# A change to a kernel

A Trainium2 kernel in Tile. Each change is traced through the code before it is run; then its result is given, and at the end why.

## The inputs

From the reference program:

~~~python
D_MODEL = 2048
BATCH = 1
SEQ = 256
DEPTH = 1
CTX_LEN = 256
GRID_W = 64
RW_HEAD = 64
RW_WIDTH = D_MODEL // 2
RW_HEADS = RW_WIDTH // RW_HEAD
DECAY_LORA = 64
AAA_LORA = 64
CONV_W = 3
GN_EPS = 64e-5
MLA_HEADS = 8
QK_NOPE = 128
QK_ROPE = 64
QK_DIM = QK_NOPE + QK_ROPE
V_HEAD = 128
MLA_WIDTH = MLA_HEADS * V_HEAD
Q_LORA = 512
KV_LORA = 256
ROPE_BASE = 10000.0
Q_BLOCK = 128
EPS = 1e-6
IN_WIDTHS = (3 * RW_WIDTH,
             RW_WIDTH,
             2 * DECAY_LORA,
             2 * AAA_LORA,
             Q_LORA,
             KV_LORA,
             QK_ROPE,
             MLA_WIDTH,
             2 * D_MODEL)
IN_WIDTH = sum(IN_WIDTHS)
kernel_name = "hybrid_rwkv7_mla_prefix_dit_block"
f32 = jnp.float32
_drawn_inputs = setup_inputs
def setup_inputs(seed: int = 0) -> dict:
    key = jax.random.key(seed)
    ks = iter(jax.random.split(key, 32))
    nrm = lambda shape, s: jax.random.normal(next(ks), shape, f32) * s
    D = D_MODEL
    conv_centre = jnp.array([0.0, 1.0, 0.0], f32)[None, :, None]
    return {
        "x": nrm((BATCH, SEQ, D), 1.0),
        "c": nrm((BATCH, D), 1.0),
        "ctx": nrm((BATCH, CTX_LEN, D), 1.0),
        "c_ctx": nrm((D,), 1.0),
        "norm_w": 1.0 + nrm((DEPTH, D), 0.05),
        "w_mod": nrm((DEPTH, D, 3 * D), 0.5 * D ** -0.5),
        "b_mod": nrm((DEPTH, 3 * D), 0.01),
        "w_in": nrm((DEPTH, D, IN_WIDTH), D ** -0.5),
        "conv_rkv": conv_centre + nrm((DEPTH, CONV_W, 3 * RW_WIDTH), 0.2),
        "w0": jax.random.uniform(next(ks), (DEPTH, 2, RW_WIDTH), f32, -4.0, 1.0),
        "w_decay_up": nrm((DEPTH, 2, DECAY_LORA, RW_WIDTH), 0.1 * DECAY_LORA ** -0.5),
        "a0": nrm((DEPTH, 2, RW_WIDTH), 0.5),
        "w_a_up": nrm((DEPTH, 2, AAA_LORA, RW_WIDTH), 0.5 * AAA_LORA ** -0.5),
        "k_k": 0.85 + nrm((DEPTH, RW_WIDTH), 0.05),
        "k_a": 1.0 + nrm((DEPTH, RW_WIDTH), 0.05),
        "r_k": nrm((DEPTH, RW_HEADS, RW_HEAD), 0.1),
        "ln_x_w": 1.0 + nrm((DEPTH, RW_WIDTH), 0.05),
        "ln_x_b": nrm((DEPTH, RW_WIDTH), 0.01),
        "q_norm_w": 1.0 + nrm((DEPTH, Q_LORA), 0.05),
        "w_uq": nrm((DEPTH, Q_LORA, MLA_HEADS * QK_DIM), Q_LORA ** -0.5),
        "kv_norm_w": 1.0 + nrm((DEPTH, KV_LORA), 0.05),
        "w_ukv": nrm((DEPTH, KV_LORA, MLA_HEADS * (QK_NOPE + V_HEAD)), KV_LORA ** -0.5),
        "q_gain": 1.0 + nrm((DEPTH, QK_DIM), 0.05),
        "k_gain": 1.0 + nrm((DEPTH, QK_DIM), 0.05),
        "w_branch_rwkv": nrm((DEPTH, RW_WIDTH, D), RW_WIDTH ** -0.5),
        "w_branch_mla": nrm((DEPTH, MLA_WIDTH, D), MLA_WIDTH ** -0.5),
        "w_out": nrm((DEPTH, D, D), D ** -0.5),
    }
def setup_inputs(seed=0):
    import zlib
    import numpy as np
    out = dict(_drawn_inputs(seed))
    spreads = {}
    factors = {'c_ctx': 2.721,
     'norm_w': 3.056,
     'b_mod': 6.903,
     'w_decay_up': 64.0,
     'k_k': 200.0,
     'k_a': 5.99,
     'ln_x_w': 189.801,
     'ln_x_b': 200.0,
     'q_norm_w': 33.243,
     'w_uq': 6.361,
     'kv_norm_w': 34.882,
     'q_gain': 34.015,
     'k_gain': 34.458}
    for name, (base, spread) in spreads.items():
        noise = np.random.default_rng([zlib.crc32(name.encode()), seed]).standard_normal(out[name].shape)
        drawn = base * np.exp(spread * noise) if base else spread * noise
        out[name] = __import__('jax').numpy.asarray(drawn.astype(out[name].dtype))
    for name, factor in factors.items():
        out[name] = (out[name] * factor).astype(out[name].dtype)
    return out
~~~

## The kernel

This version passes the check below. Parts that the changes do not touch are left out, as marked.

~~~python
import math
from contextlib import ExitStack
import concourse.bass as bass
import concourse.tile as tile
from concourse import mybir
from concourse._compat import with_exitstack
F32 = mybir.dt.float32
F32R = mybir.dt.float32r
I32 = mybir.dt.int32
AF = mybir.ActivationFunctionType
ALU = mybir.AluOpType
AX = mybir.AxisListType
P = 128
D = 2048
KT = D // P
T = 256
TT = 2 * T
NPAIR = 8
CH = 64
NCK = TT // CH
NU = NCK
C0 = math.exp(-0.5)
MAGIC = float(0x5F3759DF)
QK_SCALE = 192.0 ** -0.5
_CW = [("ident", 128), ("ones", 128), ("tri", 130), ("mq", 128), ("mr", 128),
       ("z16", 128), ("z32", 128), ("bones", 128), ("hsel", 2),
       ("hmean", 2), ("sel2", 2), ("cos", 64), ("sin", 64)]
CO = {}
# ... lines 29 to 32 left out
NCONST = _o
_VW = [("norm", 16), ("bsh", 16), ("bsc", 16), ("bg", 16), ("cr", 24), ("ck", 24), ("cv", 24),
       ("a0", 16), ("kk", 8), ("ka", 8), ("rk", 8), ("lnw", 8), ("lnb", 8),
       ("qn", 4), ("kvn", 2), ("qg", 1), ("kg", 1), ("c", 32)]
VO = {}
# ... lines 38 to 41 left out
NVEC = _o
NSP = 3
LAG = 2
ORD2 = ''
NS1 = 0
NWM = 11
PRE = 1
LW = 1
NW = 3
MGN = [5, 3, 3, 3, 3, 3, 3, 8]
BGU = 1.2
BGM = 1.0
BG0 = 20
M1 = 20
FPB = 1
HP = 500
HS = 1
PB = 1
PF = 1
TLS = False
ORD1 = 'PAD'
ENG = {'P': mybir.EngineType.PE, 'A': mybir.EngineType.Activation, 'D': mybir.EngineType.DVE, 'S': mybir.EngineType.SP}
@with_exitstack
# ... lines 65 to 84 left out
):
    nc = tc.nc
    V, S, E = nc.vector, nc.scalar, nc.tensor
    PSUM = bass.MemoryType.PSUM
    cst = ctx.enter_context(tc.tile_pool(name="cst", bufs=1))
    wp = ctx.enter_context(tc.tile_pool(name="wp", bufs=2))
    dram = ctx.enter_context(tc.tile_pool(name="dram", bufs=2, space=bass.MemoryType.DRAM))
    cc = cst.tile([P, NCONST], F32, name="cc")
    vv = cst.tile([P, NVEC], F32, name="vv")
    nc.sync.dma_start(vv, vecs)
    nc.sync.dma_start(cc, consts)
    def con(name):
        o, w = CO[name]
        return cc[:, o:o + w]
    def vec(name, i, n=1):
        o, w = VO[name]
        return vv[:, o + i:o + i + n]
    ident = con("ident")
    dv = cst.tile([P, 48], F32, name="dv")
# ... lines 104 to 107 left out
    hmh = cst.tile([P, KT, TT], F32R, name="hmh")
    hml = cst.tile([P, KT, TT], F32R, name="hml")
    wdT = cst.tile([65, 2, TT], F32, name="wdT")
    adT = cst.tile([P, TT], F32, name="adT")
    V.memset(wdT[64:65], 1.0)
    ssil = cst.tile([P, KT, 32], F32, name="ssil")
    def rsqrt(pool, out_ap, x, n, tag="rs"):
        y = pool.tile([P, n], F32, name="rs_y", tag=tag + "_y")
        z = pool.tile([P, n], F32, name="rs_z", tag=tag + "_z")
        V.tensor_scalar(z.bitcast(I32), x.bitcast(I32), 1, None, ALU.arith_shift_right)
        V.tensor_scalar(y.bitcast(I32), z.bitcast(I32), -1.0, MAGIC, ALU.mult, ALU.add)
        for i in range(3):
            V.scalar_tensor_tensor(z, y, -0.5, y, ALU.mult, ALU.mult)
            V.tensor_tensor(z, z, x, ALU.mult)
            V.scalar_tensor_tensor(out_ap if i == 2 else y, z, 1.5, y, ALU.add, ALU.mult)
    def split(src, n, hi, lo):
        S.copy(hi, src)
        V.tensor_tensor(lo, src, hi.bitcast(F32), ALU.subtract)
    def weights(src, n, pool=wp, bufs=NSP):
        w = wp.tile([P, n], F32, name="w", tag="w", bufs=NW)
        nc.sync.dma_start(w, src)
        for i in range(2):
            h = pool.tile([P, n // 2], F32R, name="wh", tag="wh", bufs=bufs)
            l = pool.tile([P, n // 2], F32R, name="wl", tag="wl", bufs=bufs)
            with tc.high_priority(HP):
                split(w[:, n // 2 * i:n // 2 * i + n // 2], n // 2, h, l)
            yield h, l
    def mm3(ps, ah, al, bh, bl, start, stop):
        E.matmul(ps, lhsT=ah, rhs=bh, start=start, stop=False)
        E.matmul(ps, lhsT=ah, rhs=bl, start=False, stop=False)
        E.matmul(ps, lhsT=al, rhs=bh, start=False, stop=stop)
    def conv(dst, ps, taps, j, n):
        S.activation(dst, ps, AF.Copy, scale=vec(taps, 8 + j))
        d3 = dst.rearrange("p (n t) -> p n t", t=T)
        p3 = ps.rearrange("p (n t) -> p n t", t=T)
        V.scalar_tensor_tensor(d3[:, :, 1:T], p3[:, :, 0:T - 1], vec(taps, j), d3[:, :, 1:T], ALU.mult, ALU.add)
        V.scalar_tensor_tensor(d3[:, :, 0:T - 1], p3[:, :, 1:T], vec(taps, 16 + j), d3[:, :, 0:T - 1], ALU.mult, ALU.add)
    ckv = {}
    cvs = ExitStack()
    cvp = cvs.enter_context(tc.tile_pool(name="cvp", bufs=2))
    with tc.tile_pool(name="p1", bufs=2) as p1, tc.tile_pool(name="pp1", bufs=1, space=PSUM) as pp1:
        cv2 = vec("c", 0, 32)
        st = p1.tile([P, 32], F32, name="st", bufs=1)
        S.activation(st, cv2, AF.Tanh, scale=0.5)
# ... lines 152 to 155 left out
        def mod_a(k):
            pm = pp1.tile([P, 512], F32, name="pm", tag="m", bufs=2)
            for r in range(4):
                wm = p1.tile([P, 4, 256], F32, name="wm", tag="wm", bufs=NWM)
                nc.sync.dma_start(wm, w_mod_ss[k][:, 4 * r:4 * r + 4])
                for g in range(4):
                    E.matmul(pm[32 * g:32 * g + 32, 0:256], lhsT=ssil[:, 4 * r + g], rhs=wm[:, g],
                             start=r == 0, stop=r == 3, tile_position=(0, 32 * g))
            part = p1.tile([P, 256], F32, name="part", tag="part")
            S.copy(part, pm[:, 0:256])
            pms[k], parts[k] = pm, part
        def mod_b(k):
            pm, part = pms.pop(k), parts.pop(k)
            for i in range(2):
                E.matmul(pm[:, 256 + 2 * i:258 + 2 * i], lhsT=part[:, 128 * i:128 * i + 128], rhs=con("sel2"),
                         start=True, stop=True)
            mod = p1.tile([P, 4], F32, name="mod", tag="mod", bufs=4)
            V.tensor_scalar(mod[:, 0:2], pm[:, 256:258], vec("bsh", k), None, ALU.add)
            V.tensor_scalar(mod[:, 2:4], pm[:, 258:260], vec("bsc", k), 1.0, ALU.add, ALU.add)
            V.tensor_scalar(mod[:, 2:4], mod[:, 2:4], vec("norm", k), None, ALU.mult)
            mods[k] = mod
# ... lines 177 to 179 left out
        xT = p1.tile([P, KT, TT], F32, name="xT", bufs=1)
        for q in range(4):
            nc.sync.dma_start(xT[:, 4 * q:4 * q + 4], xcT[:, 4 * q:4 * q + 4])
        pst = pp1.tile([P, TT], F32, name="pst", tag="a3")
        for k in range(KT):
            sq = p1.tile([P, TT], F32, name="sq", tag="sq", bufs=4)
# ... lines 186 to 192 left out
        sqs = p1.tile([P, TT], F32, name="sqs", tag="sq", bufs=4)
        S.copy(sqs, pst)
        pst = pp1.tile([P, TT], F32, name="pst", tag="a4")
        for i in range(4):
            E.matmul(pst[:, 2 * i:2 * i + 2], lhsT=sqs[:, 128 * i:128 * i + 128], rhs=con("ones")[:, 0:2], start=True, stop=True)
        ms = p1.tile([P, 8], F32, name="ms", bufs=1)
        V.tensor_scalar(ms, pst[:, 0:8], 1.0 / (32 * D), 1e-6, ALU.mult, ALU.add)
        rms = p1.tile([P, 8], F32, name="rms", bufs=1)
        rsqrt(p1, rms, ms, 8)
        pst = pp1.tile([P, TT], F32, name="pst", tag="a5")
        for i in range(4):
            dg = p1.tile([P, P], F32, name="dg")
            V.tensor_scalar(dg, ident, rms[:, 2 * i:2 * i + 1], None, ALU.mult)
            E.matmul(pst[:, 128 * i:128 * i + 128], lhsT=con("ones"), rhs=dg, start=True, stop=True)
        rsb = p1.tile([P, TT], F32, name="rsb", bufs=1)
        S.copy(rsb, pst)
        acc = [pp1.tile([P, TT], F32, name=f"a{i}", tag=f"a{i}") for i in range(6)]
        wks = {}
        def first(k, half):
            wh, wl = wks[k][half]
            for i in range(3 * half, 3 * half + 3):
                cs = slice(128 * (i % 3), 128 * (i % 3) + 128)
                mm3(acc[i], wh[:, cs], wl[:, cs], hmh[:, k], hml[:, k], k == 0, k == KT - 1)
        with (tc.manual_schedule(engines={ENG[c] for c in ORD1}) if ORD1 else ExitStack()):
            for k in range(KT + LAG):
# ... lines 218 to 223 left out
                if k < KT:
# ... lines 225 to 227 left out
                    hx = p1.tile([P, TT], F32, name="hx", tag="hx")
# ... lines 229 to 238 left out
        for p in range(2):
            ck = cvp.tile([P, TT], F32, name="ck", tag="ck")
            conv(ck, acc[2 + 2 * p], "ck", p, 2)
            cv = cvp.tile([P, TT], F32, name="cv", tag="cv")
            conv(cv, acc[3 + 2 * p], "cv", p, 2)
            ckv[p] = (ck, cv)
    pp = ctx.enter_context(tc.tile_pool(name="pp", bufs=2, space=PSUM))
    def proj_g(tile_i, n):
        ps = pp.tile([P, 512], F32, name="acc", tag="acc", bufs=2)
        for q in range(2):
            for i, (wh, wl) in enumerate(weights(w_proj[tile_i, q], 1024)):
                for k in range(4):
                    cs = slice(128 * k, 128 * k + 128)
                    kk = 8 * q + 4 * i + k
                    mm3(ps[:, 0:n], wh[:, cs], wl[:, cs], hmh[:, kk, 0:n], hml[:, kk, 0:n], kk == 0, kk == KT - 1)
                    if n > T or k % 2:
                        yield
        return ps[:, 0:n]
    def whole(g):
        while True:
            try:
                next(g)
            except StopIteration as e:
                return e.value
    def proj(tile_i, n):
        return whole(proj_g(tile_i, n))
    gT = cst.tile([P, KT], F32, name="gT")
    def gate_g(j):
        pm = pp.tile([P, 512], F32, name="acc", tag="acc", bufs=2)
        for q in range(2):
            wg = wp.tile([P, 8, P], F32, name="w", tag="w", bufs=NW)
            nc.sync.dma_start(wg, w_mod_g[j, q])
            for k in range(8):
                g = k % 4
                E.matmul(pm[32 * g:32 * g + 32, 0:P], lhsT=ssil[:, 8 * q + k], rhs=wg[:, k],
                         start=q == 0 and k < 4, stop=q == 1 and k >= 4, tile_position=(0, 32 * g))
            yield
        part = wp.tile([P, P], F32, name="gpart", bufs=1)
        S.copy(part, pm[:, 0:P])
        E.matmul(pm[:, 256:258], lhsT=part, rhs=con("sel2"), start=True, stop=True)
        V.tensor_scalar(gT[:, j:j + 1], pm[:, 256:257], vec("bg", j), None, ALU.add)
    dr1 = ctx.enter_context(tc.tile_pool(name="dr1", bufs=1, space=bass.MemoryType.DRAM))
    thd = dr1.tile([2 * KT, P, T], F32, name="thd")
    def merge_gate_g(i):
        ps = yield from proj_g(40 + i, T)
        th = wp.tile([P, T], F32, name="th", tag="th", bufs=2)
        S.activation(th, ps, AF.Tanh, scale=0.5)
        nc.sync.dma_start(thd[i], th)
    zmd = dr1.tile([8, P, T], F32, name="zmd")
    kvd = dr1.tile([P, 2, TT], F32, name="kvd")
    qdd = dr1.tile([P, 4, T], F32, name="qdd")
    krd = dr1.tile([64, TT], F32, name="krd")
    def zm_g(i):
        ps = yield from proj_g(16 + i, T)
        th = wp.tile([P, T], F32, name="th", tag="th", bufs=2)
        S.activation(th, ps, AF.Tanh, scale=0.5)
        V.scalar_tensor_tensor(th, th, 1.0, ps, ALU.add, ALU.mult)
        nc.sync.dma_start(zmd[i], th)
        done.add(("zm", i))
    done = set()
    def spill(dst, ps):
        th = wp.tile([P, T], F32, name="th", tag="th", bufs=2)
        t = th[0:dst.shape[0]]
        S.copy(t, ps)
        nc.sync.dma_start(dst, t)
    def kv_g(i):
        ps = yield from proj_g(76 + i, TT)
        for j in range(2):
            spill(kvd[:, i, T * j:T * j + T], ps[:, T * j:T * j + T])
    def q_g(i):
        spill(qdd[:, i], (yield from proj_g(72 + i, T)))
        done.add(("q", i))
    def kr_g():
        ps = pp.tile([P, 512], F32, name="acc", tag="acc", bufs=2)
        for i, (wh, wl) in enumerate(weights(w_kr, 1024)):
            for k in range(8):
                cs = slice(64 * k, 64 * k + 64)
                kk = 8 * i + k
                mm3(ps[0:64], wh[:, cs], wl[:, cs], hmh[:, kk], hml[:, kk], kk == 0, kk == KT - 1)
                yield
        for j in range(2):
            spill(krd[:, T * j:T * j + T], ps[0:64, T * j:T * j + T])
    def run(g, n=1):
        for _ in range(n):
            if g is not None and next(g, "end") == "end":
                return None
        return g
    def silu_gate(dst, ps, tmp):
        S.activation(tmp, ps, AF.Tanh, scale=0.5)
        V.scalar_tensor_tensor(dst, tmp, 1.0, ps, ALU.add, ALU.mult)
    orwd = dr1.tile([P, 8, T], F32, name="orwd")
    with tc.tile_pool(name="rw", bufs=1) as rw:
        WTs = []
        for i in range(2):
            WTs.append(rw.tile([P, 2, NU, CH], F32, name=f"WT{i}"))
            V.memset(WTs[i], 0.0)
        def mask(n):
            return con(n).rearrange("p (d t) -> p d t", d=2)
        mq, mr, z16, z32 = mask("mq"), mask("mr"), mask("z16"), mask("z32")
        hss = [slice(0, 64), slice(64, 128)]
        def t2(name):
            return rw.tile([P, 512], F32, name=name, tag="t2", bufs=3)
        def t1(name):
            return rw.tile([P, 256], F32, name=name, tag="t1", bufs=1)
        def t3(name):
            return rw.tile([P, 512], F32, name=name, tag="t3", bufs=3)
        def f1(name):
            return rw.tile([P, 256], F32, name=name, tag="f1", bufs=2)
        def wk():
            return pp.tile([P, 512], F32, name="wk", tag="wk", bufs=2)
        def lvp():
            return pp.tile([P, 512], F32, name="lv", tag="lv", bufs=2)
        def chp():
            return pp.tile([P, 512], F32, name="chp", tag="ch", bufs=2)
        def v4(t):
            return t.rearrange("p (d c t) -> p d c t", d=2, c=4)
        def u4(t):
            return t.rearrange("p (d c) t -> p d c t", d=2)
        ES = 264
        def ecols(t, o0, o1):
            st = ES + o1 - o0
            return t[:, o0:o0 + 2 * st].rearrange("p (d x) -> p d x", d=2)[:, :, 0:260].rearrange(
                "p d (c t) -> p d c t", t=65)[:, :, :, 0:64]
        crs, gzs, kks, bons, halves = {}, {}, {}, {}, {}
        def bg_k(p):
            ck = cvp.tile([P, TT], F32, name="ck", tag="ck")
            conv(ck, (yield from proj_g(3 * 8 + p, TT)), "ck", p, 2)
            cv = cvp.tile([P, TT], F32, name="cv", tag="cv")
            conv(cv, (yield from proj_g(4 * 8 + p, TT)), "cv", p, 2)
            ckv[p] = (ck, cv)
        def bg_r(p):
            cr = rw.tile([P, T], F32, name="cr", bufs=2)
            conv(cr, (yield from proj_g(p, T)), "cr", p, 1)
            crs[p] = cr
        def bg_z(p):
            gz = rw.tile([P, T], F32, name="gz", bufs=2)
            ps = yield from proj_g(8 + p, T)
            silu_gate(gz, ps, rw.tile([P, T], F32, name="gzt"))
            gzs[p] = gz
        def unit_keys(p):
            ck, cv = ckv[p]
            sq = t2("sq")
            S.activation(sq, ck, AF.Square, scale=vec("kk", p))
            ps = wk()
            for i in range(4):
                E.matmul(ps[:, 2 * i:2 * i + 2], lhsT=sq[:, 128 * i:128 * i + 128], rhs=con("hsel"), start=True, stop=True)
            nrm = rw.tile([P, 8], F32, name="nrm")
            V.tensor_scalar(nrm, ps[:, 0:8], 1e-12, None, ALU.add)
            rn = rw.tile([P, 8], F32, name="rn")
            rsqrt(rw, rn, nrm, 8)
            rnb = t2("rnb")
            V.tensor_copy(rnb.rearrange("p (a c) -> p a c", c=CH), rn.unsqueeze(2).to_broadcast([P, 8, CH]))
            yield
            ps = wk()
            for i in range(4):
                E.transpose(ps[:, 128 * i:128 * i + 128], rnb[:, 128 * i:128 * i + 128], ident)
            kk = rw.tile([P, TT], F32, name="kk")
            V.scalar_tensor_tensor(kk, ck, vec("kk", p), ps, ALU.mult, ALU.mult)
            kks[p] = kk
        def front(h):
            p, lat = h // 2, h % 2
            if not lat:
                yield from unit_keys(p)
                yield
            ck, cv = ckv[p]
            kk, cr = kks[p], crs.get(p)
            t0 = 0 if lat else T
            WT = WTs[lat]
            ts = slice(t0, t0 + T)
            wu = rw.tile([65, 2, P], F32, name="wu", tag="wu")
            au = rw.tile([P, 2, P], F32, name="au", tag="au")
            nc.sync.dma_start(wu, wup[p])
            nc.sync.dma_start(au, aup[p])
            def dirs(ap):
                return ap.rearrange("p (c t) -> p c t", t=CH).unsqueeze(1).to_broadcast([P, 2, 4, CH])
# ... lines 414 to 421 left out
            yield
# ... lines 423 to 432 left out
            yield
            Ep = rw.tile([P, 2 * ES + 8], F32, name="Ep")
            En = rw.tile([P, 2 * ES + 8], F32, name="En")
            for d in range(2):
# ... lines 437 to 443 left out
                yield
# ... lines 445 to 447 left out
            Q = rw.tile([P, 2, 4, na, CH], F32, name="QR" if lat else "Qc")
# ... lines 449 to 452 left out
            BK = rw.tile([P, 8, 2, CH], F32, name="BK")
            BK5 = BK.rearrange("p (d c) a t -> p d c a t", d=2)
            for g in range(2):
# ... lines 456 to 458 left out
                V.tensor_tensor(BK5[hs, :, :, 1 - g], v4(km)[hs], ecols(En, 1, 0)[hs], ALU.mult)
            if lat:
                V.tensor_tensor(Q[:, :, :, 1], dirs(cr), ecols(Ep, 1, 0), ALU.mult)
            AQ = rw.tile([P, 2, 8, CH], F32, name="AQ", bufs=2)
            AQd = AQ.rearrange("p h (d c) t -> p h d c t", d=2)
            AR = rw.tile([P, 2, 2, 4, CH], F32, name="AR") if lat else None
            nb = 4 // na
            for cp in range(na):
                for g in range(2):
# ... lines 468 to 474 left out
                    V.tensor_tensor(AQd[:, g, :, cs], pv[:, :, :, 0], mq.unsqueeze(2).to_broadcast([P, 2, nb, CH]), ALU.mult)
                    if lat:
                        V.tensor_tensor(AR[:, g, :, cs], pv[:, :, :, 1], mr.unsqueeze(2).to_broadcast([P, 2, nb, CH]), ALU.mult)
                    yield
            dl = dram.tile([8, 8, 16, 16], F32, name="dl", tag="dl")
# ... lines 480 to 483 left out
            ln = rw.tile([64, 16, 16], F32, name="ln", tag="ln")
            nc.sync.dma_start(ln.rearrange("p r c -> p (r c)"), dl.rearrange("u h r c -> (u h) (r c)"))
            with tc.high_priority(HS):
                X = rw.tile([64, 16, 16], F32, name="X")
                V.tensor_copy(X[0:32], ln[0:32])
                V.tensor_copy(X[32:64], ln[32:64].rearrange("p r c -> p c r"))
                pr = rw.tile([64, 16, 16], F32, name="pr", tag="ln")
# ... lines 491 to 496 left out
                wt = rw.tile([64, 2, 16, 16], F32, name="wt")
                XT = X.rearrange("p r c -> p c r")
# ... lines 499 to 502 left out
            dw = dram.tile([2, 8, 8, 16, 16], F32, name="dw", tag="dw")
            nc.sync.dma_start(dw.rearrange("w u h r c -> (u h) w (r c)"), wt.rearrange("p w r c -> p w (r c)"))
            WTu = WT.rearrange("p w u t -> p (w u) t")
# ... lines 506 to 510 left out
            rho = rw.tile([P, 10], F32, name="rho", bufs=2)
# ... lines 512 to 519 left out
            if lat:
# ... lines 521 to 523 left out
                ps = wk()
                E.matmul(ps[:, 0:T], lhsT=con("bones"), rhs=kms, start=True, stop=True)
                bon = rw.tile([P, T], F32, name="bon", bufs=2)
                V.tensor_tensor(bon, cv[:, 0:T], ps[:, 0:T], ALU.mult)
                bons[p] = bon
                yield
            UV = rw.tile([P, 2, 8, CH], F32, name="UV", bufs=2)
# ... lines 531 to 535 left out
            for g in range(2):
                dst = hss[1 - g]
                for b in range(2):
                    src = pv[hss[b], :, 64 * g:64 * g + 64].unsqueeze(1).to_broadcast([64, 2, 2, CH])
                    if b == 0:
                        S.copy(UV6[dst, g, :, :, b], src)
                    else:
                        V.tensor_copy(UV6[dst, g, :, :, b], src)
            yield
            BKT = rw.tile([P, 8, P], F32, name="BKT", bufs=2)
            for i in range(2):
# ... lines 547 to 550 left out
                yield
            halves[h] = (Q, AQ, AR, UV, BKT, rho)
        state = {}
        def back(h):
            p, lat = h // 2, h % 2
            Q, AQ, AR, UV, BKT, rho = halves.pop(h)
            WT = WTs[lat]
            def lev(fn):
                ps = lvp()
                for u in range(8):
                    for g in range(2):
                        fn(ps[hss[g], 64 * u:64 * u + 64], hss[g], g, u)
                return v4(ps)
            def msk(z):
                return z.unsqueeze(2).to_broadcast([P, 2, 4, CH])
            def blk(t, hs, u):
                return t[hs, 64 * u:64 * u + 64]
            Z = t3("Z")
            ps = lev(lambda o, hs, g, u: E.matmul(o, lhsT=AQ[hs, g, u], rhs=WT[hs, 1, u], start=True, stop=True))
            V.tensor_tensor(v4(Z), ps, msk(z16), ALU.mult)
            yield
            AV = rw.tile([P, 8, CH], F32, name="AV")
            ps = lvp()
            for u in range(8):
                for g in range(2):
                    E.matmul(ps[hss[g], 64 * u:64 * u + 64], lhsT=AQ[hss[1 - g], g, u], rhs=UV[hss[1 - g], g, u],
                             start=True, stop=True)
            S.copy(u4(AV), v4(ps))
            yield
            T1 = t3("T1")
            ps = lev(lambda o, hs, g, u: E.matmul(o, lhsT=WT[hs, 0, u], rhs=blk(Z, hs, u), start=True, stop=True))
            V.tensor_tensor(v4(T1), u4(WT[:, 1]), ps, ALU.add)
            yield
            W1 = t3("W1")
            ps = lev(lambda o, hs, g, u: E.matmul(o, lhsT=blk(Z, hs, u), rhs=WT[hs, 0, u], start=True, stop=True))
            V.tensor_tensor(v4(W1), u4(WT[:, 0]), ps, ALU.add)
            yield
# ... lines 588 to 590 left out
            yield
            W2 = rw.tile([P, 8, CH], F32, name="W2", bufs=2)
            ps = lev(lambda o, hs, g, u: E.matmul(o, lhsT=blk(Z2, hs, u), rhs=blk(W1, hs, u), start=True, stop=True))
            V.tensor_tensor(u4(W2), v4(W1), ps, ALU.add)
            yield
            M = state.get(p)
            if lat:
                Y = rw.tile([P, 8, CH], F32, name="Y")
                Ml = rw.tile([P, P], F32, name="Mn", tag="Mn", bufs=2)
# ... lines 600 to 602 left out
                M = Ml
            for s in range(4):
# ... lines 605 to 609 left out
                if M is not None and not last:
                    Mr = rw.tile([P, P], F32, name="Mr")
# ... lines 612 to 614 left out
                xs = rw.tile([P, 2, CH], F32, name="xs", bufs=2)
                if M is None:
                    V.tensor_copy(xs, AV[:, usl])
                else:
# ... lines 619 to 624 left out
                    yield
# ... lines 626 to 636 left out
                yield
                if not last:
# ... lines 639 to 643 left out
                    Mn = rw.tile([P, P], F32, name="Mn", tag="Mn", bufs=2)
# ... lines 645 to 660 left out
                if not last:
                    M = Mn
                yield
            state[p] = M
            if not lat:
                return
            y = f1("y")
            V.tensor_tensor(y.rearrange("p (c t) -> p c t", t=CH), Y[:, 0:4], Y[:, 4:8], ALU.add)
            ps = chp()
            E.matmul(ps[:, 0:T], lhsT=con("bones"), rhs=y, start=True, stop=True)
            V.scalar_tensor_tensor(y, ps[:, 0:T], -1.0 / CH, y, ALU.mult, ALU.add)
            ysq = f1("ysq")
            S.activation(ysq, y, AF.Square)
            yield
# ... lines 675 to 677 left out
            va = rw.tile([P, 4], F32, name="va")
            V.tensor_scalar(va, ps[:, 0:4], 64e-5, None, ALU.add)
            rv = rw.tile([P, 4], F32, name="rv")
# ... lines 681 to 683 left out
            yield
# ... lines 685 to 692 left out
            yield
        def background():
            yield from bg_r(0)
            yield from bg_z(0)
            for p in range(NPAIR):
                if p + 1 < NPAIR:
                    if p + 1 not in ckv:
                        yield from bg_k(p + 1)
                    yield from bg_r(p + 1)
                    yield from bg_z(p + 1)
                yield from gate_g(2 * p)
                yield from gate_g(2 * p + 1)
                for _ in range(MGN[p]):
                    if extra:
                        yield from extra.pop(0)
            while extra:
                yield from extra.pop(0)
        extra = [merge_gate_g(i) for i in range(M1)] + [kv_g(i) for i in range(2)] + [kr_g()] + \
            [q_g(i) for i in range(4)] + [zm_g(i) for i in range(8)] + [merge_gate_g(i) for i in range(M1, 2 * KT)]
        bg = background()
        ord2 = ExitStack()
        if ORD2:
            ord2.enter_context(tc.manual_schedule(engines={ENG[c] for c in ORD2}))
        due = 0.0
        for h in range(2 * NPAIR + 1):
            p = h // 2
            if h < 2 * NPAIR:
                while p not in ckv or (h % 2 and p not in crs):
                    next(bg)
            f = front(h) if h < 2 * NPAIR else None
            b = back(h - 1) if h else None
            while f is not None or b is not None:
                with tc.high_priority(PB):
                    b = run(b)
                with tc.high_priority(PF):
                    f = run(f, FPB)
                due += BGU
                while due >= 1:
                    due -= 1
                    next(bg, None)
        ord2.close()
        while ("q", 3) not in done:
            next(bg)
    cvs.close()
    late = ctx.enter_context(tc.tile_pool(name="late", bufs=1))
    obh = {1: late.tile([P, 8, T], F32R, name="obh1")}
    obl = {1: late.tile([P, 8, T], F32R, name="obl1")}
    with tc.tile_pool(name="ml", bufs=2) as ml:
        gb = ml.tile([P, 128], F32, name="gb", bufs=1)
# ... lines 742 to 746 left out
        def wk():
            return pp.tile([P, 512], F32, name="wk", tag="wk", bufs=2)
        def big():
            return pp.tile([P, 512], F32, name="lv", tag="lv", bufs=2)
        def sco():
            return pp.tile([P, 512], F32, name="chp", tag="ch", bufs=2)
        def rope(dst, src, i, nh):
            s4 = src.rearrange("p n (h a f) -> p n h a f", h=2, a=2)
            d4 = dst.rearrange("p n (h a f) -> p n h a f", h=2, a=2)
            tm = ml.tile([P, 2, 2, 2, 16], F32, name="ropet", tag="ropet")
            c_, s_ = cos3[:, i], sin3[:, i]
            for n in range(nh):
                for a in range(2):
                    V.tensor_tensor(tm[:, n, :, a], s4[:, n, :, 1 - a], s_, ALU.mult)
                    V.tensor_tensor(d4[:, n, :, a], s4[:, n, :, a], c_, ALU.mult)
                V.tensor_tensor(d4[:, n, :, 0], d4[:, n, :, 0], tm[:, n, :, 0], ALU.subtract)
                V.tensor_tensor(d4[:, n, :, 1], d4[:, n, :, 1], tm[:, n, :, 1], ALU.add)
        ss = ml.tile([P, 16], F32, name="ss", bufs=1)
        rs = ml.tile([P, 8], F32, name="rs", bufs=1)
        rs2 = ml.tile([P, 8], F32, name="rs2", bufs=1)
        junk = ml.tile([P, 192], F32, name="junk", bufs=1)
        kr = ml.tile([P, 4, 64], F32, name="kr", bufs=1)
        krr = ml.tile([P, 2, 64], F32, name="krr", bufs=1)
        kvh = ml.tile([P, 2, TT], F32R, name="kvh", bufs=1)
        kvl = ml.tile([P, 2, TT], F32R, name="kvl", bufs=1)
        qnh = ml.tile([P, 4, T], F32R, name="qnh", bufs=1)
        qnl = ml.tile([P, 4, T], F32R, name="qnl", bufs=1)
        def down():
            kvr = ml.tile([P, 2, TT], F32, name="kvr", tag="raw")
            nc.sync.dma_start(kvr, kvd)
            krw = ml.tile([64, TT], F32, name="krw", bufs=1)
            nc.sync.dma_start(krw, krd)
            qdr = ml.tile([P, 4, T], F32, name="qdr", tag="raw")
            nc.sync.dma_start(qdr, qdd)
            pss = wk()
            for k in range(2):
                sq = ml.tile([P, TT], F32, name="sq", tag="Pm")
# ... lines 784 to 787 left out
            sq = ml.tile([P, TT], F32, name="sq", tag="Pm")
# ... lines 789 to 792 left out
            for j in range(2):
                sq = ml.tile([P, 2, T], F32, name="sq", tag="Pm")
# ... lines 795 to 800 left out
            st = ml.tile([P, 40], F32, name="st", bufs=1)
# ... lines 802 to 827 left out
        def up(hp):
# ... lines 829 to 836 left out
            qf = ml.tile([P, 2, 2, 192], F32, name="qf", bufs=1)
            sq = ml.tile([P, 16], F32, name="sqs")
# ... lines 839 to 843 left out
            vf = ml.tile([P, 4, 2, 128], F32, name="vf")
            kf = ml.tile([P, 4, 2, 128], F32, name="kf", bufs=1)
# ... lines 846 to 860 left out
            rq = ml.tile([P, 12], F32, name="rq")
            rsqrt(ml, rq, sq[:, 0:12], 12)
            rk = ml.tile([P, 8], F32, name="rk")
# ... lines 864 to 867 left out
            qT = ml.tile([P, 2, T], F32, name="qT")
            qrT = ml.tile([P, T], F32, name="qrT")
            qr = ml.tile([P, 2, 2, 64], F32, name="qr")
            qg = ml.tile([P, 2, 2, 64], F32, name="qgt", bufs=1)
# ... lines 872 to 884 left out
            kT = ml.tile([P, 2, TT], F32, name="kT")
            krT = ml.tile([P, TT], F32, name="krT")
            krh = ml.tile([P, 4, 2, 64], F32, name="krh", bufs=1)
# ... lines 888 to 903 left out
        def attend(hp):
            qT, qrT, kT, krT, vf, rq = ups.pop(hp)
            for h in range(2):
                hh = 2 * hp + h
                gm = ml.tile([P, T], F32, name="gm")
# ... lines 909 to 912 left out
                PT = ml.tile([P, 4, T], F32, name="PT")
                pend = []
                for i in range(2):
# ... lines 916 to 920 left out
                    st = ml.tile([P, 4], F32, name="sm")
                    V.tensor_reduce(st[:, 0:1], psc, AX.X, ALU.max)
                    V.scalar_tensor_tensor(st[:, 1:2], st[:, 0:1], -1.0, sc, ALU.mult, ALU.mult)
                    Pm = ml.tile([P, TT], F32, name="Pm", tag="Pm")
# ... lines 925 to 939 left out
                og = ml.tile([P, T], F32, name="og")
# ... lines 941 to 943 left out
        due = 0.0
# ... lines 945 to 954 left out
    mg = ctx.enter_context(tc.tile_pool(name="mg", bufs=2))
    obh[0] = mg.tile([P, 8, T], F32R, name="obh0", bufs=1)
    obl[0] = mg.tile([P, 8, T], F32R, name="obl0", bufs=1)
    orw = mg.tile([P, 8, T], F32, name="orw", bufs=1)
# ... lines 959 to 962 left out
    for _ in bg:
        pass
    mh = mg.tile([P, KT, T], F32R, name="mh", bufs=1)
    ml_ = mg.tile([P, KT, T], F32R, name="mlo", bufs=1)
    for j in range(KT):
        tm = []
        for b in range(2):
            th = mg.tile([P, T], F32, name=f"gth{b}")
            nc.sync.dma_start(th, thd[16 * b + j])
            ps = pp.tile([P, 512], F32, name="chp", tag="ch", bufs=2)
# ... lines 973 to 976 left out
            t = mg.tile([P, T], F32, name=f"gt{b}")
# ... lines 978 to 982 left out
    for cb in range(4):
        cs = slice(512 * cb, 512 * cb + 512)
        pg = pp.tile([P, 512], F32, name="wk", tag="wk", bufs=2)
        for j in range(4):
            dg = mg.tile([P, P], F32, name="dg")
            V.tensor_scalar(dg, ident, gT[:, 4 * cb + j:4 * cb + j + 1], None, ALU.mult)
            E.matmul(pg[:, 128 * j:128 * j + 128], lhsT=con("ones"), rhs=dg, start=True, stop=True)
        gx = mg.tile([P, 512], F32, name="gx", bufs=1)
        S.copy(gx, pg)
        tg = ("ch", "lv")[cb % 2]
        po = [pp.tile([P, 512], F32, name=tg, tag=tg, bufs=2) for i in range(2)]
# ... lines 994 to 999 left out
        for i in range(2):
            xr = mg.tile([P, 512], F32, name="xr")
            nc.sync.dma_start(xr, xn[128 * i:128 * i + 128, cs])
            o = mg.tile([P, 512], F32, name="o")
# ... lines 1004 to 1006 left out
def _constants():
# ... lines 1008 to 1017 left out
    S, Tq = s[:, None], s[None, :]
    two = lambda a, b: np.tile(np.concatenate([a, b], 1).astype(f), (2, 1))
# ... lines 1020 to 1041 left out
    def ptile(v):
        return v.reshape(-1, P).T
# ... lines 1044 to 1090 left out
_INS = ["xcT", "xn", "consts", "vecs", "gains", "w_mod_ss", "w_mod_g", "w_first", "w_proj",
        "w_kr", "wup", "aup", "w_uq", "w_ukv", "w_br", "w_out"]
def kernel(**inputs):
# ... lines 1094 to 1101 left out
    for name in _INS:
        a = laid[name]
        arrays[f"in_{name}"] = a
        args.append(nc.dram_tensor(f"in_{name}", a.shape, _mybir.dt.from_np(a.dtype), kind="ExternalInput").ap())
    args.append(nc.dram_tensor("out_0", (T, D), F32, kind="ExternalOutput").ap())
# ... lines 1107 to 1111 left out
~~~

## The check

Each version is built for the chip and then run in the instruction-level simulator with its race detector on. The run must end, and the outputs must be finite and agree with the reference within bounds. A version can fail by a data race, a semaphore race, a deadlock, NaN or inf, wrong values, a read of memory that it has not written, or a refusal by the build. The simulator fills memory that was never written with NaN and refuses most reads of bytes that still belong to an earlier tile. Tile gives a tile its slot at its first write; tiles of one tag take their slots in the order in which the code first writes them, while other ready work may be reordered; a deadlock over slots is found when the kernel is built.

## Change 1, to the kernel above

~~~diff
--- before.py
+++ after.py
@@ -42,7 +42,11 @@
 NVEC = _o
 NSP = 3
 LAG = 2
-ORD2 = ''
+ORD2 = 'P'
+LANES = 20.0
+LATX = 0.0
+LATM = 1.0
+BGR = 1
 NS1 = 0
 NWM = 11
 PRE = 1
@@ -61,6 +65,24 @@
 TLS = False
 ORD1 = 'PAD'
 ENG = {'P': mybir.EngineType.PE, 'A': mybir.EngineType.Activation, 'D': mybir.EngineType.DVE, 'S': mybir.EngineType.SP}
+class Tensor:
+    def __init__(self, engine):
+        self.engine = engine
+        self.t = 0.0
+    def matmul(self, out, lhsT, rhs, **kw):
+        n = math.prod(rhs.shape[1:])
+        if lhsT.dtype == F32R:
+            c = n
+        else:
+            c = 4 * n
+            if lhsT.shape[0] <= 64 and math.prod(lhsT.shape[1:]) <= 64:
+                c /= 2
+            c = max(c, 100)
+        self.t += c / 2400
+        return self.engine.matmul(out, lhsT=lhsT, rhs=rhs, **kw)
+    def transpose(self, *a):
+        self.t += 0.13
+        return self.engine.transpose(*a)
 @with_exitstack
 def hybrid_block(
     ctx: ExitStack,
@@ -84,7 +106,7 @@
     out: bass.AP,
 ):
     nc = tc.nc
-    V, S, E = nc.vector, nc.scalar, nc.tensor
+    V, S, E = nc.vector, nc.scalar, Tensor(nc.tensor)
     PSUM = bass.MemoryType.PSUM
     cst = ctx.enter_context(tc.tile_pool(name="cst", bufs=1))
     wp = ctx.enter_context(tc.tile_pool(name="wp", bufs=2))
@@ -359,7 +381,7 @@
             st = ES + o1 - o0
             return t[:, o0:o0 + 2 * st].rearrange("p (d x) -> p d x", d=2)[:, :, 0:260].rearrange(
                 "p d (c t) -> p d c t", t=65)[:, :, :, 0:64]
-        crs, gzs, kks, bons, halves = {}, {}, {}, {}, {}
+        crs, gzs, kks, bons, halves, lanes_end = {}, {}, {}, {}, {}, {}
         def bg_k(p):
             ck = cvp.tile([P, TT], F32, name="ck", tag="ck")
             conv(ck, (yield from proj_g(3 * 8 + p, TT)), "ck", p, 2)
@@ -379,6 +401,7 @@
             ck, cv = ckv[p]
             sq = t2("sq")
             S.activation(sq, ck, AF.Square, scale=vec("kk", p))
+            yield 1.0
             ps = wk()
             for i in range(4):
                 E.matmul(ps[:, 2 * i:2 * i + 2], lhsT=sq[:, 128 * i:128 * i + 128], rhs=con("hsel"), start=True, stop=True)
@@ -388,7 +411,7 @@
             rsqrt(rw, rn, nrm, 8)
             rnb = t2("rnb")
             V.tensor_copy(rnb.rearrange("p (a c) -> p a c", c=CH), rn.unsqueeze(2).to_broadcast([P, 8, CH]))
-            yield
+            yield 3.8
             ps = wk()
             for i in range(4):
                 E.transpose(ps[:, 128 * i:128 * i + 128], rnb[:, 128 * i:128 * i + 128], ident)
@@ -399,7 +422,6 @@
             p, lat = h // 2, h % 2
             if not lat:
                 yield from unit_keys(p)
-                yield
             ck, cv = ckv[p]
             kk, cr = kks[p], crs.get(p)
             t0 = 0 if lat else T
@@ -419,7 +441,7 @@
             sg = t2("sg")
             S.activation(sg, ps, AF.Tanh, scale=0.5)
             S.activation(sg, sg, AF.Copy, scale=0.5, bias=0.5)
-            yield
+            yield 0.0
             ps = wk()
             for d in range(2):
                 E.matmul(ps[:, T * d:T * d + T], lhsT=au[:, d], rhs=adT[:, ts], start=True, stop=True)
@@ -430,7 +452,7 @@
             V.tensor_scalar(km, th, hka[:, p:p + 1], oka[:, p:p + 1], ALU.mult, ALU.add)
             V.tensor_tensor(v4(km), v4(km), dirs(ck[:, ts]), ALU.mult)
             V.scalar_tensor_tensor(v4(th), v4(th), 1.0, dirs(kk[:, ts]), ALU.add, ALU.mult)
-            yield
+            yield 1.0
             Ep = rw.tile([P, 2 * ES + 8], F32, name="Ep")
             En = rw.tile([P, 2 * ES + 8], F32, name="En")
             for d in range(2):
@@ -441,7 +463,9 @@
                 sgn = -C0 if d == 0 else C0
                 S.activation(Ep[:, ES * d:ES * d + 260], ps[:, 0:260], AF.Exp, scale=sgn)
                 S.activation(En[:, ES * d:ES * d + 260], ps[:, 0:260], AF.Exp, scale=-sgn)
-                yield
+                if d == 0:
+                    yield 0.0
+            yield "free"
             Ep3 = [Ep[:, ES * d:ES * d + 260].rearrange("p (c t) -> p c t", t=65) for d in range(2)]
             En3 = [En[:, ES * d:ES * d + 260].rearrange("p (c t) -> p c t", t=65) for d in range(2)]
             na = 2 if lat else 1
@@ -459,6 +483,7 @@
                 V.tensor_tensor(BK5[hs, :, :, 1 - g], v4(km)[hs], ecols(En, 1, 0)[hs], ALU.mult)
             if lat:
                 V.tensor_tensor(Q[:, :, :, 1], dirs(cr), ecols(Ep, 1, 0), ALU.mult)
+            yield 4.7
             AQ = rw.tile([P, 2, 8, CH], F32, name="AQ", bufs=2)
             AQd = AQ.rearrange("p h (d c) t -> p h d c t", d=2)
             AR = rw.tile([P, 2, 2, 4, CH], F32, name="AR") if lat else None
@@ -475,7 +500,7 @@
                     V.tensor_tensor(AQd[:, g, :, cs], pv[:, :, :, 0], mq.unsqueeze(2).to_broadcast([P, 2, nb, CH]), ALU.mult)
                     if lat:
                         V.tensor_tensor(AR[:, g, :, cs], pv[:, :, :, 1], mr.unsqueeze(2).to_broadcast([P, 2, nb, CH]), ALU.mult)
-                    yield
+                    yield 0.4
             dl = dram.tile([8, 8, 16, 16], F32, name="dl", tag="dl")
             for g in range(2):
                 for b in range(4):
@@ -502,6 +527,7 @@
                 S.copy(wt[32:64, 0], XT[32:64])
             dw = dram.tile([2, 8, 8, 16, 16], F32, name="dw", tag="dw")
             nc.sync.dma_start(dw.rearrange("w u h r c -> (u h) w (r c)"), wt.rearrange("p w r c -> p w (r c)"))
+            lanes_end[h] = E.t + LANES
             WTu = WT.rearrange("p w u t -> p (w u) t")
             for g in range(2):
                 for b in range(4):
@@ -521,12 +547,13 @@
                 kms = t1("kms")
                 V.tensor_tensor(kms, km[:, 0:T], km[:, T:TT], ALU.add)
                 V.scalar_tensor_tensor(kms, cr, vec("rk", p), kms, ALU.mult, ALU.mult)
+                yield 1.0
                 ps = wk()
                 E.matmul(ps[:, 0:T], lhsT=con("bones"), rhs=kms, start=True, stop=True)
                 bon = rw.tile([P, T], F32, name="bon", bufs=2)
                 V.tensor_tensor(bon, cv[:, 0:T], ps[:, 0:T], ALU.mult)
                 bons[p] = bon
-                yield
+                yield 0.2
             UV = rw.tile([P, 2, 8, CH], F32, name="UV", bufs=2)
             ps = wk()
             for i in range(2):
@@ -541,14 +568,14 @@
                         S.copy(UV6[dst, g, :, :, b], src)
                     else:
                         V.tensor_copy(UV6[dst, g, :, :, b], src)
-            yield
+            yield 0.2
             BKT = rw.tile([P, 8, P], F32, name="BKT", bufs=2)
             for i in range(2):
                 ps = wk()
                 for j in range(4):
                     E.transpose(ps[:, 128 * j:128 * j + 128], BK[:, 4 * i + j].rearrange("p a t -> p (a t)"), ident)
                 S.copy(BKT[:, 4 * i:4 * i + 4].rearrange("p a t -> p (a t)"), ps)
-                yield
+                yield 0.2
             halves[h] = (Q, AQ, AR, UV, BKT, rho)
         state = {}
         def back(h):
@@ -568,7 +595,7 @@
             Z = t3("Z")
             ps = lev(lambda o, hs, g, u: E.matmul(o, lhsT=AQ[hs, g, u], rhs=WT[hs, 1, u], start=True, stop=True))
             V.tensor_tensor(v4(Z), ps, msk(z16), ALU.mult)
-            yield
+            yield 0.0
             AV = rw.tile([P, 8, CH], F32, name="AV")
             ps = lvp()
             for u in range(8):
@@ -576,23 +603,23 @@
                     E.matmul(ps[hss[g], 64 * u:64 * u + 64], lhsT=AQ[hss[1 - g], g, u], rhs=UV[hss[1 - g], g, u],
                              start=True, stop=True)
             S.copy(u4(AV), v4(ps))
-            yield
+            yield 0.5
             T1 = t3("T1")
             ps = lev(lambda o, hs, g, u: E.matmul(o, lhsT=WT[hs, 0, u], rhs=blk(Z, hs, u), start=True, stop=True))
             V.tensor_tensor(v4(T1), u4(WT[:, 1]), ps, ALU.add)
-            yield
+            yield 0.0
             W1 = t3("W1")
             ps = lev(lambda o, hs, g, u: E.matmul(o, lhsT=blk(Z, hs, u), rhs=WT[hs, 0, u], start=True, stop=True))
             V.tensor_tensor(v4(W1), u4(WT[:, 0]), ps, ALU.add)
-            yield
+            yield 0.4
             Z2 = t3("Z2")
             ps = lev(lambda o, hs, g, u: E.matmul(o, lhsT=AQ[hs, g, u], rhs=blk(T1, hs, u), start=True, stop=True))
             V.tensor_tensor(v4(Z2), ps, msk(z32), ALU.mult)
-            yield
+            yield 1.2
             W2 = rw.tile([P, 8, CH], F32, name="W2", bufs=2)
             ps = lev(lambda o, hs, g, u: E.matmul(o, lhsT=blk(Z2, hs, u), rhs=blk(W1, hs, u), start=True, stop=True))
             V.tensor_tensor(u4(W2), v4(W1), ps, ALU.add)
-            yield
+            yield 1.2
             M = state.get(p)
             if lat:
                 Y = rw.tile([P, 8, CH], F32, name="Y")
@@ -622,7 +649,7 @@
                         for g in range(2):
                             E.matmul(px[hss[g], cs], lhsT=Q[hss[g], d, cks[d], 0], rhs=M[hss[g], cs], start=True, stop=True)
                     V.tensor_tensor(xs, px[:, 0:128].rearrange("p (d t) -> p d t", d=2), AV[:, usl], ALU.add)
-                    yield
+                    yield 0.7
                 pu = chp()
                 for d in range(2):
                     cs = slice(64 * d, 64 * d + 64)
@@ -634,7 +661,7 @@
                         S.copy(UV[hss[g], g, usl], src)
                     else:
                         V.tensor_copy(UV[hss[g], g, usl], src)
-                yield
+                yield 0.7
                 if not last:
                     pm = chp()
                     for d in range(2):
@@ -660,18 +687,22 @@
                     S.copy(Y[:, usl], py[:, 0:128].rearrange("p (d t) -> p d t", d=2))
                 if not last:
                     M = Mn
-                yield
+                yield 0.5
             state[p] = M
-            if not lat:
-                return
+            if lat:
+                finals.append(final(p, Y))
+        finals = []
+        def final(p, Y):
+            yield 0.3
             y = f1("y")
             V.tensor_tensor(y.rearrange("p (c t) -> p c t", t=CH), Y[:, 0:4], Y[:, 4:8], ALU.add)
+            yield 0.8
             ps = chp()
             E.matmul(ps[:, 0:T], lhsT=con("bones"), rhs=y, start=True, stop=True)
             V.scalar_tensor_tensor(y, ps[:, 0:T], -1.0 / CH, y, ALU.mult, ALU.add)
             ysq = f1("ysq")
             S.activation(ysq, y, AF.Square)
-            yield
+            yield 1.4
             ps = chp()
             for i in range(2):
                 E.matmul(ps[:, 2 * i:2 * i + 2], lhsT=ysq[:, 128 * i:128 * i + 128], rhs=con("hmean"), start=True, stop=True)
@@ -681,7 +712,7 @@
             rsqrt(rw, rv, va, 4, "rf")
             rvb = f1("rvb")
             V.tensor_copy(rvb.rearrange("p (a c) -> p a c", c=CH), rv.unsqueeze(2).to_broadcast([P, 4, CH]))
-            yield
+            yield 3.8
             ps = chp()
             for i in range(2):
                 E.transpose(ps[:, 128 * i:128 * i + 128], rvb[:, 128 * i:128 * i + 128], ident)
@@ -690,46 +721,79 @@
             V.tensor_tensor(y, y, bons[p], ALU.add)
             V.scalar_tensor_tensor(y, gzs[p], 0.5, y, ALU.mult, ALU.mult)
             nc.sync.dma_start(orwd[:, p], y)
-            yield
-        def background():
-            yield from bg_r(0)
-            yield from bg_z(0)
-            for p in range(NPAIR):
-                if p + 1 < NPAIR:
-                    if p + 1 not in ckv:
-                        yield from bg_k(p + 1)
-                    yield from bg_r(p + 1)
-                    yield from bg_z(p + 1)
-                yield from gate_g(2 * p)
-                yield from gate_g(2 * p + 1)
-                for _ in range(MGN[p]):
-                    if extra:
-                        yield from extra.pop(0)
-            while extra:
-                yield from extra.pop(0)
+        def main_tasks():
+            yield (lambda: True), bg_r(0)
+            yield (lambda: True), bg_z(0)
+            for p in range(1, NPAIR):
+                if p > 1:
+                    yield (lambda p=p: fronts > 2 * p - 3), bg_k(p)
+                yield (lambda p=p: backs > 2 * p - 3 and not finals), bg_r(p)
+                yield (lambda: True), bg_z(p)
         extra = [merge_gate_g(i) for i in range(M1)] + [kv_g(i) for i in range(2)] + [kr_g()] + \
             [q_g(i) for i in range(4)] + [zm_g(i) for i in range(8)] + [merge_gate_g(i) for i in range(M1, 2 * KT)]
+        for j in range(KT):
+            extra.insert(2 * j, gate_g(j))
+        def background():
+            todo = list(main_tasks())
+            while todo or extra:
+                if todo and todo[0][0]():
+                    task = todo.pop(0)[1]
+                elif extra:
+                    task = extra.pop(0)
+                else:
+                    yield False
+                    continue
+                for _ in task:
+                    yield True
+                yield True
         bg = background()
+        fronts, backs = 0, 0
+        def front_chain():
+            nonlocal fronts
+            for h in range(2 * NPAIR):
+                p = h // 2
+                yield (lambda: p in ckv and (h % 2 == 0 or p in crs))
+                for s_ in front(h):
+                    if s_ == "free":
+                        yield (lambda: backs >= h - 1)
+                    else:
+                        yield s_
+                fronts += 1
+        def back_chain():
+            nonlocal backs
+            for h in range(2 * NPAIR):
+                yield (lambda: fronts > h and E.t >= lanes_end[h])
+                yield from back(h)
+                backs += 1
+        chains = [[back_chain(), 0.0, None], [front_chain(), 0.0, None]]
         ord2 = ExitStack()
         if ORD2:
             ord2.enter_context(tc.manual_schedule(engines={ENG[c] for c in ORD2}))
-        due = 0.0
-        for h in range(2 * NPAIR + 1):
-            p = h // 2
-            if h < 2 * NPAIR:
-                while p not in ckv or (h % 2 and p not in crs):
-                    next(bg)
-            f = front(h) if h < 2 * NPAIR else None
-            b = back(h - 1) if h else None
-            while f is not None or b is not None:
-                with tc.high_priority(PB):
-                    b = run(b)
-                with tc.high_priority(PF):
-                    f = run(f, FPB)
-                due += BGU
-                while due >= 1:
-                    due -= 1
+        E.t = 0.0
+        while chains:
+            if finals and not any(c[0] is finals[0] for c in chains):
+                chains.append([finals[0], E.t, None])
+            for c in chains:
+                if c[2] is not None and c[2]():
+                    c[2] = None
+                    c[1] = max(c[1], E.t)
+                if c[2] is None and E.t >= c[1]:
+                    r = next(c[0], "end")
+                    if r == "end":
+                        chains.remove(c)
+                        if finals and c[0] is finals[0]:
+                            finals.pop(0)
+                    elif callable(r):
+                        c[2] = r
+                    else:
+                        c[1] = E.t + LATX + LATM * r
+                    break
+            else:
+                t = E.t
+                for _ in range(BGR):
                     next(bg, None)
+                if E.t == t:
+                    E.t += 0.2
         ord2.close()
         while ("q", 3) not in done:
             next(bg)
~~~

### Trace

1. Hunks in order.
- Constants: `ORD2 = 'P'`, `LANES`, `LATX`, `LATM`, `BGR`.
- Class `Tensor` wraps PE calls and adds a Python clock `t`.
- `E = Tensor(nc.tensor)`.
- `lanes_end` dict added.
- `unit_keys` and `front`: bare yields become numbers; new yields after `sq`, after `Q`, after `kms`; `yield "free"` sits before the writes of `Q`, `AQ`, `AR`, `WT`, `UV`, `BKT`, `rho`.
- `background` becomes guarded tasks, with `gate_g(j)` inserted into `extra`.
- The driver loop becomes `chains`.

2. Wrapper. The printed calls are `E.matmul(ps, lhsT=..., rhs=...)` plus `start`, `stop` and `tile_position`, which `**kw` forwards. Transposes are positional, so `*a` forwards them. `.shape` and `.dtype` feed only the clock. No instruction is altered. Calls in left-out lines cannot be seen.

3. `ORD2 = 'P'` fixes PE to code order. Could that lock on slots? It could only if, in code order, a tag has more live tiles than `bufs`. The PSUM tags are acc, wk, lv and ch at 2 each, 8 banks. In the printed segments each `wk()`, `lvp()` and `chp()` result is consumed before the next yield. `pm` and `py` share a segment, which makes two. The new yields come before `ps = wk()`, not inside its life. PSUM closes.

4. `WTs[lat]` is a fixed buffer, rewritten by `front(h)` and read by `back(h-2)`. Is the write coded before those reads? `yield (lambda: backs >= h - 1)` holds `front(h)` until backs 0 to h-2 are fully emitted. For h=2, backs>=1, so back(0) is done. For h=15, backs>=14, so back(13) is done. The lambda sees the suspended generator's own h, which is the right value. `AQ`, `UV`, `BKT` and `rho` (bufs=2) and `QR`, `Qc` and `AR` (one slot, used on alternate halves) get the same protection.

5. `ck`/`cv` have 2 slots. `bg_k(p)` for p=2 waits for `fronts > 1`, so fronts 0 and 1 are emitted and pair 0 is free. Pair 1 comes from phase one, hence `if p > 1`. For p=7, fronts > 11. Sound.

6. `cr`, `gz` and `bon` have 2 slots. `bg_r(p)` waits for `backs > 2 * p - 3 and not finals`. For p=2, backs>=2 and the list is empty, so final(0) is emitted. `bg_z(2)` follows it, and `front(5)`, which writes bon 2, needs `p in crs`. All three slots are free by then.

7. `Y` has one slot and its reader is now deferred. final(0) is queued when back(1) ends, and the next `Y` is written in back(3). back(3) needs `E.t >= lanes_end[3]`, set 20 units after front(3) passes its "free" point, which itself needs back(1) finished. final(0) reads `Y` on its second step, 0.3 units after its first. back and front both have waits in that stretch, so it gets turns.

8. `gzs[p]` is used in the last step of final(p). `bg_z(p)` is next in `todo` after `bg_r(p)`, about 5 units of PE clock, and 20 units plus back's own waits lie between. It is present. Can the Python loop stall? Each idle trip adds 0.2 to the clock, and every guard that can be false depends on chains, background tasks or that clock, which can advance. No stall appears.

9. How does a final enter the loop? The head of the loop reads
`while chains:` then `if finals and not any(c[0] is finals[0] for c in chains): chains.append(...)`.
So the emptiness test comes before the append.
First trips: back(1) ends inside the `next` that continues into `back_chain`'s h=2. That yields a lambda, so the chain stays listed, and the next trip appends final(0). Good.
Middle: after back(7), the same holds, since h=8 follows.

10. Last trip, h=15. After its last `yield 0.5`, `back(15)` resumes, runs `state[p] = M` and `finals.append(final(p, Y))`, and returns. `backs += 1` gives 16, the `range(2 * NPAIR)` loop is over, and the same `next(c[0], "end")` returns "end". `chains.remove(c)` drops the back chain. `finals[0]` is final(7), not `c[0]`, so nothing is popped. `break`, then `while chains:` is tested.

11. Is any other chain still listed then? `back(15)` could start only with `fronts > 15`. `fronts` becomes 16 in the call that exhausts `front_chain`, so that entry was removed before back(15) began. final(6) was queued at the end of back(13). It needs 6.3 units of waits, whereas back(14), the 20 units tied to front(15)'s lanes and the whole of back(15) came after. So final(6) is gone and `chains` is `[]`.

12. The loop exits with final(7) still in `finals`, never advanced. The following lines are `ord2.close()` and `while ("q", 3) not in done: next(bg)`. Neither touches `finals`, and `bg` runs only projection and gate tasks. The only printed write of `orwd` is `nc.sync.dma_start(orwd[:, p], y)` in `final`, executed for p = 0 to 6. `orwd[:, 7]`, 128 x 256 fp32, is never written.

13. Who reads it? `orw = mg.tile([P, 8, T], ...)` matches `orwd` in shape. The load and its split into `obh[0]`/`obl[0]` lie in left-out lines 959 to 962, unchanged by the diff. In the passing code all eight pairs of the RWKV branch feed the output, so slot 7 is read. Those bytes are unwritten DRAM, which the simulator fills with NaN. `obh[0][:, 7]` is made from them and the branch matmul contracts over it, so every output element depends on them.

14. Remaining places. The `gate_g` insertions keep kv, kr and q in order, and all 16 `gT` columns are written before `for _ in bg: pass` ends. `todo` is empty by then, so that loop ends too. No space grows.

15. Weighing. Slot and `WT` ordering hold, and no race is visible. The dropped final(7) happens on every schedule, because it is decided in Python. It should be met as a read of never-written `orwd[:, 7]`. The same fault would appear as NaN if only values were judged, which is the second possibility. The forecast is failure by reading unwritten memory.

Verdict before the run: it reads memory that it has not written, or goes out of bounds (chance of passing: 4 in 100).

### Result

The version produced NaN or inf.

~~~text
NonfiniteError: orwd_1296 has 32768 nan elements, 25%
~~~

## Trying a fix

Steps 10 to 13 found this: `final(7)` never runs. The message's 32768 NaN elements of `orwd` are 128 x 256, slot 7. Its 25% implies 131072 elements, likely a four-pair read in left-out lines. The loop must also run while `finals` is not empty.

~~~diff
--- before.py
+++ after.py
@@ -771,5 +771,5 @@
             ord2.enter_context(tc.manual_schedule(engines={ENG[c] for c in ORD2}))
         E.t = 0.0
-        while chains:
+        while chains or finals:
             if finals and not any(c[0] is finals[0] for c in chains):
                 chains.append([finals[0], E.t, None])
~~~

With `chains` empty and `final(7)` queued, the loop enters again, appends it and steps it to its end, where `finals.pop(0)` lets the loop close. Its matmuls stay inside `ord2` and its tiles inside pools `rw` and `pp`; `bons[7]` and `gzs[7]` exist by then. An exhausted `bg` is harmless, since the clock still gains 0.2. The remaining risk is a later fault, in values or a race, that the NaN stop hid. Chance of passing: 90 in 100.

The patched version passed the check.

The pass confirms that the loop condition was the fault. The patched version was not run on a chip. The patch cures the fault: pair 7's final now runs and writes its slot, and no overlap or other part of the change is given up. Appending a queued final that is not listed yet, after `chains.remove(c)` and the `finals.pop(0)`, should mend it too, but that was not run. The four-pair read behind the 25% is a guess at left-out lines, and no run tested it.

## Why change 1 failed

A generator's instructions exist only if something advances it, and the driver's loop condition decides how long that goes on. `while chains:` counts listed chains and not queued finals, and the append stands inside the loop, so a final queued by the call that empties the list is lost. Before the change these instructions were the tail of `back` itself, which the old loop ran to its end.

A chip is harmed too, by the code: pair 7 of the branch would come from stale DRAM (not run).

The trace in hindsight. The trace had the cause right and ranked the first symptom wrongly. Steps 10 to 12 decided it. Step 15 is false where it says "It should be met as a read of never-written": the message is a NonfiniteError on NaN elements of `orwd`, which the step put second. Step 7 is false in "20 units after front(3) passes its": `lanes_end[h] = E.t + LANES` stands after the `dw` DMA, well past the "free" yield, which only strengthens the closure. The 6.3 units of step 11 recount as 0.3 + 0.8 + 1.4 + 3.8. Step 13 rested on left-out lines for the reader of slot 7. The patched version's pass settles the doubts of steps 3 to 8 for the simulator only.

To carry over. When a tail is split off into a queue that a driver loop drains, check the last trip: either the loop condition counts queued items that are not yet listed, or they are listed before the condition is tested again. Otherwise, unless something after the loop drains the queue, the item queued by the last worker is lost.
